# A change to a kernel

A Trainium2 kernel in Tile for eight cores. Each change is traced through the code before it is run; then its result is given, and at the end why.

## The inputs

From the reference program:

~~~python
D_MODEL = 2048
BATCH = 1
SEQ = 512
DEPTH = 1
D_MIX = D_MODEL
CHUNK = 128
SGU_GROUPS = 8
SGU_DIM = (D_MIX // 2) // SGU_GROUPS
SGU_WIDTH = SGU_GROUPS * SGU_DIM
HEAD_DIM = 64
N_Q_HEADS = (D_MIX // 2) // HEAD_DIM
N_KV_HEADS = 2
WINDOW = 128
ATTN_WIDTH = N_Q_HEADS * HEAD_DIM
KV_WIDTH = N_KV_HEADS * HEAD_DIM
IN_WIDTH = 2 * SGU_WIDTH + ATTN_WIDTH + 2 * KV_WIDTH
PEER_HEADS = 8
N_KEYS = 128
N_EXPERTS = N_KEYS * N_KEYS
PEER_TOPK = 16
D_QUERY = 256
EXPERT_BLOCK = 128
EPS = 1e-6
kernel_name = "hybrid_gmlp_swa_sink_peer_block"
_first_inputs = setup_float32
_narrow_inputs = setup_float32
_drawn_inputs = setup_float32
def setup_float32(seed: int = 0) -> dict:
    key = jax.random.key(0)
    ks = jax.random.split(key, 16)
    L = DEPTH
    def nrm(k, shape, scale):
        return jax.random.normal(k, shape, jnp.float32) * scale
    return {
        "x": nrm(ks[0], (BATCH, SEQ, D_MODEL), 1.0),
        "norm1_g": 1.0 + nrm(ks[1], (L, D_MODEL), 0.01),
        "w_in": nrm(ks[2], (L, D_MODEL, IN_WIDTH), D_MODEL ** -0.5),
        "sgu_ln_g": 1.0 + nrm(ks[3], (L, SGU_GROUPS, SGU_DIM), 0.01),
        "sgu_ln_b": nrm(ks[4], (L, SGU_GROUPS, SGU_DIM), 0.01),
        "w_spatial": nrm(ks[5], (L, SGU_GROUPS, CHUNK, CHUNK), CHUNK ** -0.5),
        "b_spatial": 1.0 + nrm(ks[6], (L, SGU_GROUPS, CHUNK), 0.01),
        "attn_sinks": nrm(ks[7], (L, N_Q_HEADS), 0.5),
        "w_out": nrm(ks[8], (L, D_MIX, D_MODEL), D_MIX ** -0.5),
        "norm2_g": 1.0 + nrm(ks[9], (L, D_MODEL), 0.01),
        "w_query": nrm(ks[10], (L, D_MODEL, PEER_HEADS * D_QUERY), D_MODEL ** -0.5),
        "sub_keys": nrm(ks[11], (L, 2, N_KEYS, D_QUERY // 2), (D_QUERY // 2) ** -0.5),
        "expert_down": nrm(ks[12], (L, N_EXPERTS, D_MODEL), D_MODEL ** -0.5),
        "expert_up": nrm(ks[13], (L, N_EXPERTS, D_MODEL), PEER_HEADS ** -0.5),
        "norm_f_g": 1.0 + nrm(ks[14], (D_MODEL,), 0.01),
    }
def setup_float32(seed=0):
    import zlib
    import numpy as np
    out = dict(_first_inputs(seed))
    spreads = {}
    factors = {}
    for name, (base, spread) in spreads.items():
        noise = np.random.default_rng([zlib.crc32(name.encode()), seed]).standard_normal(out[name].shape)
        drawn = base * np.exp(spread * noise) if base else spread * noise
        out[name] = __import__('jax').numpy.asarray(drawn.astype(out[name].dtype))
    for name, factor in factors.items():
        out[name] = (out[name] * factor).astype(out[name].dtype)
    return out
def setup_float32(seed=0):
    out = dict(_narrow_inputs(seed))
    wider = {'norm1_g': 4.32,
     'sgu_ln_g': 7.29,
     'sgu_ln_b': 7.58,
     'b_spatial': 5.83,
     'attn_sinks': 11.51,
     'norm2_g': 3.79,
     'norm_f_g': 6.27}
    for name, times in wider.items():
        mean = out[name].mean()
        out[name] = (mean + times * (out[name] - mean)).astype(out[name].dtype)
    return out
def setup_float32(seed=0):
    import zlib
    import numpy as np
    out = dict(_drawn_inputs(seed))
    spreads = {}
    factors = {}
    for name, (base, spread) in spreads.items():
        noise = np.random.default_rng([zlib.crc32(name.encode()), seed]).standard_normal(out[name].shape)
        drawn = base * np.exp(spread * noise) if base else spread * noise
        out[name] = __import__('jax').numpy.asarray(drawn.astype(out[name].dtype))
    for name, factor in factors.items():
        out[name] = (out[name] * factor).astype(out[name].dtype)
    return out
def setup_inputs():
    return {k: jnp.asarray(v).astype(jnp.bfloat16) for k, v in setup_float32(0).items()}
~~~

## The kernel

This version passes the check below. Parts that the changes do not touch are left out, as marked.

~~~python
from contextlib import ExitStack
import concourse.bass as bass
import concourse.tile as tile
from concourse import mybir
BF = mybir.dt.bfloat16
F32 = mybir.dt.float32
U32 = mybir.dt.uint32
ALU = mybir.AluOpType
ACTF = mybir.ActivationFunctionType
AX = mybir.AxisListType
ALL = ("core_a", "core_b", "hbm")
GROUPS = [list(range(8))]
EPS = 1e-6
NEG = -1e30
MARK = -3e38
ON_PE = (0, 1)
def input_shard_spec():
    return {
        "sgu_ln_g": (None, ALL, None),
        "sgu_ln_b": (None, ALL, None),
        "w_spatial": (None, ALL, None, None),
        "b_spatial": (None, ALL, None),
# ... lines 23 to 29 left out
def kernel(tc, ins, outs):
# ... lines 31 to 40 left out
    with es:
# ... lines 42 to 44 left out
        P = es.enter_context(tc.sbuf_pool(name="persist", bufs=1))
        PS = es.enter_context(tc.psum_pool(name="ps", bufs=1))
        def pg(shape=(128, 512), dt=F32, name="pg"):
            return PS.tile(list(shape), dt, name=name, tag="g", bufs=4)
        def pt(shape=(128, 1024), dt=BF, name="pt"):
            return PS.tile(list(shape), dt, name=name, tag="t", bufs=2)
        def pd(shape=(128, 1024), dt=BF, name="pd"):
            return PS.tile(list(shape), dt, name=name, tag="d", bufs=2)
        ident = P.tile([128, 128], BF, name="ident")
        blk1 = P.tile([128, 128], BF, name="blk1")
        half = P.tile([128, 1], F32, name="half")
        dT = [P.tile([128, 16, 128], BF, name=f"dT{i}") for i in range(16)]
        h2T = P.tile([128, 2, 8, 2, 256], BF, name="h2T")
        x2 = P.tile([128, 4, 256], BF, name="x2")
        gf = P.tile([128, 256], BF, name="gf")
        skT = P.tile([128, 2, 128], BF, name="skT")
        qTr = P.tile([128, 2, 512], BF, name="qTr")
        rbc2 = P.tile([128, 512], BF, name="rbc2")
        xt = P.tile([128, 4, 256], BF, name="xt")
        xr = P.tile([128, 2, 512], BF, name="xr")
        p1 = ExitStack()
        A = p1.enter_context(tc.sbuf_pool(name="p1", bufs=1))
        gsm = A.tile([16, 128], BF, name="gsm")
        wsp = A.tile([128, 128], BF, name="wsp")
        g2s = A.tile([1, 256], BF, name="g2s")
        bsp = A.tile([1, 128], BF, name="bsp")
        snk = A.tile([128, 2], BF, name="snk")
        lng = A.tile([128, 2, 128], BF, name="lng")
        sk = A.tile([128, 2, 128], BF, name="sk")
        wo = A.tile([128, 16, 256], BF, name="wo")
        xo = A.tile([128, 4, 256], BF, name="xo")
        wq = A.tile([128, 16, 256], BF, name="wq")
        dns = []
        dn_pool = []
        def load_dn():
            i = len(dns)
            if 3 <= i < 5:
                dn = dn_pool[0].tile([128, 2048], BF, name=f"dnx{i}")
            else:
                dn = P.tile([128, 2048], BF, name="dn", tag="dn", bufs=3)
            src = down_d[128 * i:128 * (i + 1), :]
            if i in ON_PE:
                nc.sync.dma_start(out=dn[:], in_=src)
            else:
                for e in range(4):
                    nc.sync.dma_start(out=dn[:, 512 * e:512 * (e + 1)],
                                      in_=src[32 * e:32 * (e + 1)].rearrange("a (g c) -> g a c", g=4))
            dns.append(dn)
        def dp_pe(i, hf):
            tp = pd(name="dp")
            v = dns[i][:].rearrange("e (p k) -> e k p", k=16)
            for k in range(8):
                nc.tensor.transpose(tp[:, 128 * k:128 * (k + 1)], v[:, 8 * hf + k], ident[:])
            return i, hf, tp
        def dp_ev(st, eng="a"):
            i, hf, tp = st
            dst = dT[i][:, 8 * hf:8 * hf + 8, :].rearrange("p k e -> p (k e)")
            if eng == "a":
                nc.scalar.copy(dst, tp[:])
            else:
                nc.vector.tensor_copy(dst, tp[:])
        def dpv(i, hf):
            v = dns[i][:].rearrange("p (e b k) -> p k e b", e=4, k=16)
            nc.vector.transpose(dT[i][:, 8 * hf:8 * hf + 8, :].rearrange("p k (e a) -> p k e a", e=4),
                                v[:, 8 * hf:8 * hf + 8])
        onef = A.tile([128, 128], F32, name="onef")
        oneb = A.tile([128, 128], BF, name="oneb")
        identf = A.tile([128, 128], F32, name="identf")
        mask = A.tile([128, 2, 256], BF, name="mask")
        kz = [A.tile([128, 512], BF, name=f"kz{h}") for h in range(2)]
        io_p = A.tile([128, 128], mybir.dt.int32, name="io_p")
        io_f = A.tile([128, 128], F32, name="io_f")
        g1T = A.tile([128, 16], F32, name="g1T")
        ss = A.tile([128, 4], F32, name="ss")
        rstd = A.tile([128, 4], F32, name="rstd")
        dg = A.tile([128, 4, 128], F32, name="dg")
        rbc1 = A.tile([128, 512], F32, name="rbc1")
        g2T = A.tile([128, 2], F32, name="g2T")
        wspT = A.tile([128, 128], BF, name="wspT")
        snf = A.tile([128, 2], F32, name="snf")
        vk = A.tile([128, 4, 192], BF, name="vk")
        vg = A.tile([128, 4, 128], BF, name="vg")
        qT = A.tile([128, 512], BF, name="qT")
        ut = A.tile([128, 512], BF, name="ut")
        uT = A.tile([128, 512], BF, name="uT")
        mx = A.tile([128, 2, 2, 2], F32, name="mx")
        nmx = A.tile([128, 2, 2, 2], F32, name="nmx")
        esk = A.tile([128, 2, 2, 2], F32, name="esk")
        den = A.tile([128, 2, 2, 2], F32, name="den")
        bst = A.tile([128, 4, 6], F32, name="bst")
        mv = A.tile([128, 4, 2], F32, name="mv")
        rs = A.tile([128, 4], F32, name="rs")
        vn = A.tile([128, 4, 128], BF, name="vn")
        aT = A.tile([128, 512], BF, name="aT")
        at = A.tile([128, 512], BF, name="at")
        gT = A.tile([128, 1], F32, name="gT")
        Cb = A.tile([128, 128], F32, name="Cb")
        rstd8 = A.tile([128, 4], F32, name="rstd8")
        p0 = ExitStack()
        A0 = p0.enter_context(tc.sbuf_pool(name="p0", bufs=1))
        xs = [A0.tile([128, 2048], BF, name="xs", tag="xs", bufs=4) for _ in range(4)]
        CH = ((0, 4), (4, 8), (8, 16))
        wi = [A0.tile([128, b - a, 512], BF, name=f"wi{a}") for a, b in CH]
        junk = A0.tile([128, 2048], BF, name="junk")
        xT = A0.tile([128, 16, 512], BF, name="xT")
        w_v = w_in.rearrange("(k p) c -> p k c", p=128)
        nc.scalar.dma_start(out=gsm[:], in_=ins["norm1_g"][0].rearrange("(k p) -> k p", p=128))
        def load_x(T):
            nc.sync.dma_start(out=xs[T][:], in_=x[128 * T:128 * (T + 1), :])
# ... lines 154 to 172 left out
        zero = A.tile([128, 512], BF, name="zero")
# ... lines 174 to 198 left out
        gfl = ins["norm_f_g"].rearrange("(c n) -> c n", c=8).unsqueeze(1).to_broadcast([8, 16, 256])
        def rsqrt(dst, src, scale):
            nc.gpsimd.tensor_scalar(out=dst, in0=src, scalar1=scale, scalar2=EPS, op0=ALU.mult, op1=ALU.add)
            nc.gpsimd.tensor_tensor(out=dst, in0=dst, in1=half[:, 0:1].to_broadcast([128, dst.shape[-1]]), op=ALU.pow)
        def keep_warm(n, warm=None):
            if warm is None:
                warm = pd((128, 512), F32, name="warm")
            for _ in range(n):
                nc.tensor.matmul(warm[:], zero[:, 0:128], zero[:], start=True, stop=True)
# ... lines 208 to 211 left out
        def xpose(T):
            for hf in range(2):
                tp = pt() if hf == 0 else pd()
                for k in range(8):
                    kk = hf * 8 + k
                    nc.tensor.transpose(tp[:, 128 * k:128 * (k + 1)], xs[T][:, 128 * kk:128 * (kk + 1)], ident[:])
                dst = xT[:, hf * 8:hf * 8 + 8, 128 * T:128 * (T + 1)]
                src = tp[:].rearrange("p (k t) -> p k t", k=8)
                if hf == 0:
                    nc.vector.tensor_copy(dst, src)
                else:
                    nc.scalar.copy(dst, src)
        def sumsq(T):
            nc.scalar.activation(out=junk[:], in_=xs[T][:], func=ACTF.Square, accum_out=ss[:, T:T + 1])
        def gain(c, k0=None, k1=None):
            for kk in range(k0 or CH[c][0], k1 or CH[c][1]):
                w = wi[c][:, kk - CH[c][0], :]
                nc.vector.tensor_scalar(out=w, in0=w, scalar1=g1T[:, kk:kk + 1], scalar2=None, op0=ALU.mult)
# ... lines 230 to 233 left out
        def proj(c, p, k0=0, k1=4):
            cs = slice(256 * p, 256 * p + 256)
            for k in range(k0, k1):
                kk = 4 * c + k
                wk_ = wi[min(c, 2)][:, kk - CH[min(c, 2)][0], :]
                wvk = wk_.rearrange("p (m z c) -> p m z c", m=2, z=2)
                for b in range(2):
                    T = 2 * p + b
                    nc.tensor.matmul(zn[p][:, b, :], xT[:, kk, 128 * T:128 * (T + 1)], wvk[:, :, 1, :],
                                     start=(kk == 0 and b == 0), stop=(kk == 15 and b == 1))
                nc.tensor.matmul(qu[p][:, 0, :], wk_[:, 256:384], xT[:, kk, cs], start=(kk == 0), stop=False)
                nc.tensor.matmul(qu[p][:, 1, :], wk_[:, 0:128], xT[:, kk, cs], start=False, stop=(kk == 15))
        xpose(0)
        xpose(1)
        sumsq(0)
        sumsq(1)
        gain(0)
        proj(0, 0)
        xpose(2)
        xpose(3)
        sumsq(2)
        sumsq(3)
        gain(1)
        proj(0, 1)
        proj(1, 0)
        proj(1, 1)
        gain(2, 8, 12)
        rsqrt(rstd[:], ss[:], 1.0 / 2048)
        nc.gpsimd.tensor_scalar(out=rstd8[:], in0=rstd[:], scalar1=0.125, scalar2=0.0, op0=ALU.mult, op1=ALU.add)
        nc.vector.tensor_tensor(out=dg[:], in0=identf[:].unsqueeze(1).to_broadcast([128, 4, 128]),
                                in1=rstd[:].unsqueeze(2).to_broadcast([128, 4, 128]), op=ALU.mult)
        gain(2, 12, 16)
        rbp = pt((128, 512), F32, name="rbp")
        nc.tensor.matmul(rbp[:], onef[:], dg[:].rearrange("p a b -> p (a b)"), start=True, stop=True)
        nc.scalar.copy(rbc1[:], rbp[:])
        proj(2, 0)
        smq = pt(name="smq")
        for d in range(2):
            nc.tensor.transpose(smq[:, 2 * d:2 * d + 1], g2s[:].rearrange("o (p d) -> o d p", d=2)[:, d], ident[0:1, 0:1])
        nc.tensor.transpose(smq[:, 4:5], lng[0:1, 0, :], ident[0:1, 0:1])
        nc.tensor.transpose(smq[:, 128:256], wsp[:], ident[:])
        nc.tensor.transpose(smq[:, 256:384], sk[:, 0, :], ident[:])
        nc.tensor.transpose(smq[:, 384:512], sk[:, 1, :], ident[:])
        nc.vector.tensor_copy(g2T[:], smq[:, 0:4:2])
        nc.vector.tensor_copy(gT[:], smq[:, 4:5])
        nc.vector.tensor_copy(wspT[:], smq[:, 128:256])
        nc.vector.tensor_copy(skT[:].rearrange("p a b -> p (a b)"), smq[:, 256:512])
        nc.vector.tensor_scalar(out=snf[:], in0=snk[:], scalar1=8.0, scalar2=None, op0=ALU.mult)
        proj(3, 0)
        def z_keys(p):
            for T in (2 * p, 2 * p + 1):
                nc.vector.tensor_scalar(out=vk[:, T, 64:192].rearrange("p (r c) -> p r c", r=2),
                                        in0=zn[p][:, T % 2, 128:192].unsqueeze(1).to_broadcast([128, 2, 64]),
                                        scalar1=rstd[:, T:T + 1], scalar2=None, op0=ALU.mult)
        def z_query(p):
            cs = slice(256 * p, 256 * p + 256)
            nc.vector.tensor_copy(qT[:, cs], qu[p][:, 0, :])
        def z_gelu(p):
            cs = slice(256 * p, 256 * p + 256)
            nc.vector.tensor_tensor(out=ut[:, cs], in0=qu[p][:, 1, :], in1=rbc1[:, cs], op=ALU.mult)
            for T in (2 * p, 2 * p + 1):
                nc.scalar.activation(out=vg[:, T, :], in_=zn[p][:, T % 2, 0:128], func=ACTF.Gelu, scale=rstd[:, T:T + 1])
            nc.scalar.activation(out=uT[:, cs], in_=ut[:, cs], func=ACTF.Gelu)
        def z_values(p):
            for T in (2 * p, 2 * p + 1):
                nc.scalar.activation(out=vk[:, T, 0:64], in_=zn[p][:, T % 2, 192:256], func=ACTF.Copy,
                                     scale=rstd[:, T:T + 1])
        def ln_stats(p):
            for T in (2 * p, 2 * p + 1):
                nc.vector.bn_stats(out=bst[:, T, :], in_=vg[:, T, :])
                nc.vector.bn_aggr(out=mv[:, T, :], in_=bst[:, T, :])
            rsqrt(rs[:, 2 * p:2 * p + 2], mv[:, 2 * p:2 * p + 2, 1], 1.0)
        def ln_apply(p):
            for T in (2 * p, 2 * p + 1):
                nc.vector.tensor_scalar(out=vn[:, T, :], in0=vg[:, T, :], scalar1=mv[:, T, 0:1], scalar2=rs[:, T:T + 1],
                                        op0=ALU.subtract, op1=ALU.mult)
        def keys(p):
            cs = slice(256 * p, 256 * p + 256)
            tk = pt((128, 256), name="tk")
            for b in range(2):
                nc.tensor.transpose(tk[:, 128 * b:128 * (b + 1)], vk[:, 2 * p + b, 64:192], ident[:])
            nc.vector.tensor_copy(kz[0][0:64, cs], tk[0:64, :])
            nc.scalar.copy(kz[1][64:128, cs], tk[64:128, :])
        scs = {}
        def scores(p):
            for h in range(2):
                sc = scs[p, h] = pg((128, 2, 256), name="sc")
                mk = mask[:] if p == 0 else mask[:, 1, :].unsqueeze(1).to_broadcast([128, 2, 256])
                nc.tensor.matmul(sc[:], ident[:], mk, start=True, stop=False)
                for b in range(2):
                    T = 2 * p + b
                    lo = 128 if T == 0 else 0
                    nc.tensor.matmul(sc[:, b, lo:256], qT[:, 128 * T:128 * (T + 1)],
                                     kz[h][:, 128 * T - 128 + lo:128 * T + 128], start=False, stop=(b == 1))
        sk8 = snf[:].unsqueeze(2).to_broadcast([128, 2, 2])
        def maxes(p):
            for h in range(2):
                nc.vector.tensor_reduce(out=mx[:, p, h, :], in_=scs[p, h][:], axis=AX.X, op=ALU.max)
            nc.vector.tensor_tensor(out=mx[:, p], in0=mx[:, p], in1=rstd[:, 2 * p:2 * p + 2].unsqueeze(1).to_broadcast([128, 2, 2]),
                                    op=ALU.mult)
            nc.vector.tensor_tensor(out=mx[:, p], in0=mx[:, p], in1=sk8, op=ALU.max)
            nc.vector.tensor_scalar(out=nmx[:, p], in0=mx[:, p], scalar1=-0.125, scalar2=None, op0=ALU.mult)
            nc.vector.tensor_tensor(out=esk[:, p], in0=sk8, in1=mx[:, p], op=ALU.subtract)
        pb = [A.tile([128, 2, 2, 256], BF, name=f"pb{p}") for p in range(2)]
        def exps(p):
            for h in range(2):
                for b in range(2):
                    T = 2 * p + b
                    nc.scalar.activation(out=pb[p][:, h, b, :], in_=scs[p, h][:, b, :], func=ACTF.Exp,
                                         scale=rstd8[:, T:T + 1], bias=nmx[:, p, h, b:b + 1],
                                         accum_out=den[:, p, h, b:b + 1])
            nc.scalar.activation(out=esk[:, p], in_=esk[:, p], func=ACTF.Exp, scale=0.125)
        def gated_mix(p):
            cs = slice(256 * p, 256 * p + 256)
            sp = pt((128, 256), F32, name="sp")
            for b in range(2):
                nc.tensor.matmul(sp[:, 128 * b:128 * (b + 1)], vn[:, 2 * p + b, :], wspT[:], start=(b == 0), stop=(b == 1))
            nc.vector.scalar_tensor_tensor(out=at[:, cs].rearrange("p (b t) -> p b t", b=2),
                                           in0=sp[:].rearrange("p (b t) -> p b t", b=2), scalar=gT[:],
                                           in1=Cb[:].unsqueeze(1).to_broadcast([128, 2, 128]), op0=ALU.mult, op1=ALU.add)
            nc.vector.tensor_tensor(out=aT[:, cs], in0=at[:, cs], in1=uT[:, cs], op=ALU.mult)
        def gated_send(p):
            ia = cc.remote_dma_broadcast_einops(aTf[p][:], aT[:, 256 * p:256 * p + 256], remote_sem=cc.sems[p],
                                                repeat="R p x -> S p R x")
            cc.wait_inc(cc.sems[p], ia, acquire=[aTf[p][:]])
        def att_norm(p):
            nc.vector.tensor_tensor(out=den[:, p], in0=den[:, p], in1=esk[:, p], op=ALU.add)
            nc.vector.reciprocal(den[:, p], den[:, p])
            tpp = pt((128, 2, 2, 2, 128), name="tpp")
            for h in range(2):
                for b in range(2):
                    nc.vector.tensor_scalar(out=pb[p][:, h, b, :], in0=pb[p][:, h, b, :], scalar1=den[:, p, h, b:b + 1],
                                            scalar2=None, op0=ALU.mult)
                    for s in range(2):
                        nc.tensor.transpose(tpp[:, h, b, s, :], pb[p][:, h, b, 128 * s:128 * (s + 1)], ident[:])
            return tpp
        def att_evac(tpp):
            pT = A.tile([128, 2, 2, 2, 128], BF, name="pT", tag="pT", bufs=2)
            nc.vector.tensor_copy(pT[:, 0], tpp[:, 0])
            nc.scalar.copy(pT[:, 1], tpp[:, 1])
            return pT
        def att_out(p, pT):
            ob = pt((128, 256), F32, name="ob")
            for h in range(2):
                for b in range(2):
                    T = 2 * p + b
                    ss_ = [1] if T == 0 else [0, 1]
                    for s in ss_:
                        nc.tensor.matmul(ob[64 * h:64 * h + 64, 128 * b:128 * (b + 1)], vk[:, T - 1 + s, 0:64],
                                         pT[:, h, b, s, :], start=(s == ss_[0]), stop=(s == 1))
            cs = slice(256 * p, 256 * (p + 1))
            nc.vector.tensor_copy(bT[:, cs], ob[:])
            ib = cc.remote_dma_broadcast_einops(bTf[p][:], bT[:, cs], remote_sem=cc.sems[2 + p], repeat="R p x -> S p R x")
            cc.wait_inc(cc.sems[2 + p], ib, acquire=[bTf[p][:]])
        z_keys(0)
        z_query(0)
# ... lines 390 to 410 left out
        A0 = p0.enter_context(tc.sbuf_pool(name="p0b", bufs=1))
        aTf = [A0.tile([128, 8, 256], BF, name=f"aTf{p}") for p in range(2)]
        bTf = [A0.tile([128, 8, 256], BF, name=f"bTf{p}") for p in range(2)]
        sq8 = [A0.tile([8, 256], F32, name=f"sq8{p}") for p in range(2)]
        C1 = ExitStack()
        cc = C1.enter_context(tc.collective(replica_groups=GROUPS, sems=8,
                                            shared_outs=[t[:] for t in aTf + bTf + sq8] + [h2T[:]]))
        dn_pool.append(A0)
        bT = A0.tile([128, 512], BF, name="bT")
        load_dn()
        load_dn()
        gated_send(0)
        keys(1)
# ... lines 424 to 426 left out
        h2l = [A0.tile([128, 2, 256], BF, name=f"h2l{p}") for p in range(2)]
        x2q = [A0.tile([128, 2, 256], BF, name=f"x2q{p}") for p in range(2)]
        ssr = [A0.tile([1, 256], F32, name=f"ssr{p}") for p in range(2)]
        xps = []
        def x_start(p):
            xps.append(pg((128, 2, 256), name="xp"))
            for d in range(2):
                for b in range(2):
                    nc.tensor.matmul(xps[p][:, d, 128 * b:128 * (b + 1)], xo[:, 2 * p + b, d:256:2], ident[:],
                                     start=(d == 0 and b == 0), stop=False)
        def x_part(p, z, ds=(0, 1)):
            for d in ds:
                for k in range(8):
                    nc.tensor.matmul(xps[p][:, d, :], wo[:, 8 * z + k, d:256:2], (aTf, bTf)[z][p][:, k, :],
                                     start=False, stop=(z == 1 and d == 1 and k == 7))
        def x_evac(p):
            cs = slice(256 * p, 256 * (p + 1))
            nc.vector.tensor_scalar(out=h2l[p][:, 0, :], in0=xps[p][:, 0, :], scalar1=g2T[:, 0:1], scalar2=None, op0=ALU.mult)
            nc.scalar.activation(out=h2l[p][:, 1, :], in_=xps[p][:, 1, :], func=ACTF.Copy, scale=g2T[:, 1:2])
            ih = cc.remote_dma_broadcast_einops(h2T[:, p].rearrange("p c d x -> p (c d x)"),
                                                h2l[p][:].rearrange("p d x -> p (d x)"),
                                                remote_sem=cc.sems[4 + p], repeat="R (i c) x -> S (R i) (c x)",
                                                sizes=dict(i=16, c=8))
            cc.wait_inc(cc.sems[4 + p], ih, acquire=[h2T[:, p]])
            nc.scalar.activation(out=x2q[p][:], in_=xps[p][:], func=ACTF.Square)
            nc.scalar.copy(xr[:, :, cs], xps[p][:])
        def x_sq(p):
            ssp = pt((1, 256), F32, name="ssp")
            for d in range(2):
                nc.tensor.matmul(ssp[:], oneb[:, 0:1], x2q[p][:, d, :], start=(d == 0), stop=(d == 1))
            nc.vector.tensor_copy(ssr[p][:], ssp[:])
            isq = cc.remote_dma_broadcast_einops(sq8[p][:], ssr[p][:], remote_sem=cc.sems[6 + p], repeat="R p x -> S (R p) x")
            cc.wait_inc(cc.sems[6 + p], isq, acquire=[sq8[p][:]])
        def x_trans(T):
            xtp = pt((128, 256), name="xtp")
            for d in range(2):
                nc.tensor.transpose(xtp[:, 128 * d:128 * (d + 1)], xr[:, d, 128 * T:128 * (T + 1)], ident[:])
            nc.scalar.copy(xt[:, T, :].rearrange("p (m d) -> p d m", d=2), xtp[:].rearrange("p (d m) -> p d m", d=2))
        qps = []
        def q_part(p, k0, k1):
            if k0 == 0:
                qps.append(pg((128, 2, 256), name="qp"))
            for kk in range(k0, k1):
                for s in range(2):
                    nc.tensor.matmul(qps[p][:, s, :], wq[:, kk, 128 * s:128 * (s + 1)], h2T[:, p, kk // 2, kk % 2, :],
                                     start=(kk == 0 and s == 0), stop=(kk == 15 and s == 1))
        r2c = [A0.tile([128, 2], F32, name=f"r2c{p}") for p in range(2)]
        dg2 = [A0.tile([128, 2, 128], F32, name=f"dg2{p}") for p in range(2)]
        def r2_col(p):
            r2p = pt((128, 2), F32, name="r2p")
            for b in range(2):
                nc.tensor.matmul(r2p[:, b:b + 1], sq8[p][:, 128 * b:128 * (b + 1)], onef[0:8, 0:1], start=True, stop=True)
            nc.vector.tensor_copy(r2c[p][:], r2p[:])
            rsqrt(r2c[p][:], r2c[p][:], 1.0 / 2048)
        def r2_row(p):
            nc.vector.tensor_tensor(out=dg2[p][:], in0=identf[:].unsqueeze(1).to_broadcast([128, 2, 128]),
                                    in1=r2c[p][:].unsqueeze(2).to_broadcast([128, 2, 128]), op=ALU.mult)
            rb2 = pt((128, 256), F32, name="rb2")
            nc.tensor.matmul(rb2[:], onef[:], dg2[p][:].rearrange("p a b -> p (a b)"), start=True, stop=True)
            nc.scalar.copy(rbc2[:, 256 * p:256 * p + 256], rb2[:])
        def q_evac(p):
            cs = slice(256 * p, 256 * p + 256)
            nc.vector.tensor_tensor(out=qTr[:, :, cs], in0=qps[p][:], in1=rbc2[:, cs].unsqueeze(1).to_broadcast([128, 2, 256]),
                                    op=ALU.mult)
        def h2_scale(p, c0=0, c1=8):
            for c in range(c0, c1):
                nc.vector.tensor_tensor(out=h2T[:, p, c], in0=h2T[:, p, c], op=ALU.mult,
                                        in1=rbc2[:, 256 * p:256 * p + 256].unsqueeze(1).to_broadcast([128, 2, 256]))
        tpp0 = att_norm(0)
        keep_warm(2)
        maxes(1)
        exps(1)
        x_start(0)
        x_start(1)
        pT0 = att_evac(tpp0)
        x_part(0, 0)
        att_out(0, pT0)
        ln_stats(1)
        tpp1 = att_norm(1)
        ln_apply(1)
        gated_mix(1)
        pT1 = att_evac(tpp1)
        att_out(1, pT1)
        gated_send(1)
        d0 = [dp_pe(0, 0), dp_pe(0, 1)]
        load_dn()
        dp_ev(d0[0])
        dp_ev(d0[1])
        dpv(2, 0)
        dpv(2, 1)
        dpv(3, 0)
        x_part(0, 1)
        x_evac(0)
        x_part(1, 0, (0,))
        x_sq(0)
        x_part(1, 0, (1,))
        dpv(3, 1)
        dpv(4, 0)
        x_part(1, 1)
        x_evac(1)
        keep_warm(2)
        x_sq(1)
        dpv(4, 1)
        dpv(5, 0)
        q_part(0, 0, 2)
        x_trans(0)
        q_part(0, 2, 4)
        x_trans(1)
        q_part(0, 4, 6)
        r2_col(0)
        dpv(5, 1)
        d1 = [dp_pe(1, 0), dp_pe(1, 1)]
        dp_ev(d1[0])
        load_dn()
        load_dn()
        q_part(0, 6, 14)
        r2_row(0)
        dp_ev(d1[1])
        q_part(0, 14, 16)
        q_evac(0)
        nc.vector.tensor_scalar(out=io_p[:], in0=io_p[:], scalar1=15, scalar2=None, op0=ALU.bitwise_and)
        nc.vector.tensor_copy(io_f[:], io_p[:])
        nc.vector.tensor_scalar(out=blk1[:], in0=io_f[:], scalar1=0.0, scalar2=None, op0=ALU.is_equal)
        h2_scale(0, 0, 3)
        q_part(1, 0, 2)
        x_trans(2)
        q_part(1, 2, 4)
        x_trans(3)
        r2_col(1)
        h2_scale(0, 3, 8)
        q_part(1, 4, 14)
        r2_row(1)
        q_part(1, 14, 16)
        q_evac(1)
        def down_tile(i, dp, mid=None):
            for kk in range(16):
                if kk == 8 and mid is not None:
                    mid()
                nc.tensor.matmul(dp[:], dT[i][:, kk, :], h2T[:, :, kk // 2, kk % 2, :], start=(kk == 0), stop=(kk == 15))
        dp0 = pg(name="dpm")
        down_tile(0, dp0)
        h2_scale(1)
        for _ in range(2):
            load_dn()
        C1.close()
        order.close()
        es.enter_context(tc.manual_schedule(engines={mybir.EngineType.PE, mybir.EngineType.DVE, mybir.EngineType.SP}))
        nc.gpsimd.dma_start(out=gf[:], in_=gfl)
        p0.close()
        p1.close()
        B = es.enter_context(tc.sbuf_pool(name="p2", bufs=1))
        gat = B.tile([128, 4, 16, 128], BF, name="gat")
        nc.vector.tensor_tensor(out=dp0[:, 256:512], in0=dp0[:, 256:512], in1=rbc2[:, 256:512], op=ALU.mult)
        nc.scalar.activation(out=gat[:, :, 0, :], in_=dp0[:].rearrange("p (q t) -> p q t", q=4), func=ACTF.Gelu)
        io_j = B.tile([128, 128], F32, name="io_j")
        iota = B.tile([128, 128, 8], BF, name="iota")
        nc.gpsimd.iota(io_j[:], pattern=[[1, 128]], base=0, channel_multiplier=0, allow_small_or_imprecise_dtypes=True)
        nc.gpsimd.tensor_copy(iota[:], io_j[:].unsqueeze(2).to_broadcast([128, 128, 8]))
        io16_ = B.tile([128, 16], BF, name="io16")
        nc.gpsimd.tensor_copy(io16_[:], io_j[:, 0:16])
        io16 = io16_[:]
        rcv = [B.tile([16, 8, 48], BF, name=f"rcv{q}") for q in range(4)]
        Gr = [B.tile([128, 8, 16, 16], BF, name=f"Gr{q}") for q in range(4)]
# ... lines 590 to 593 left out
        def route_c(q):
            rc3 = rc3s[q] = B.tile([16, 3, 8, 16], BF, name="rc3", tag="rc3", bufs=2)
            nc.vector.tensor_copy(rc3[:], rcv[q][:].rearrange("t r (c k) -> t c r k", c=3))
        def route_p(*qs):
            for q in qs:
                ptr = pt((128, 3, 16), name="ptr")
                for c in range(3):
                    nc.tensor.transpose(ptr[:, c, :], rc3s[q][:, c].rearrange("t r k -> t (r k)"), ident[0:16, 0:16])
                IJW = IJWs[q] = B.tile([128, 3, 16], BF, name="IJW", tag="IJW", bufs=4)
                nc.scalar.copy(IJW[:], ptr[:])
        def route_o(q, tb):
            IJW = IJWs[q]
            oA = B.tile([128, 128, 8], BF, name="oA", tag="oA", bufs=2)
            oB = B.tile([128, 128, 8], BF, name="oB", tag="oB", bufs=2)
            ohs[q, tb] = oA, oB
            def bc(c):
                return IJW[:, c, 8 * tb:8 * tb + 8].unsqueeze(1).to_broadcast([128, 128, 8])
            nc.vector.tensor_tensor(out=oA[:], in0=iota[:], in1=bc(0), op=ALU.is_equal)
            nc.vector.tensor_tensor(out=oB[:], in0=iota[:], in1=bc(1), op=ALU.is_equal)
            nc.vector.tensor_tensor(out=oA[:], in0=oA[:], in1=bc(2), op=ALU.mult)
        def route_g(q, tb):
            if tb == 0:
                Gss[q] = B.tile([128, 8, 16, 16], BF, name="Gs", tag="Gs", bufs=2)
            Gs = Gss[q]
            oA, oB = ohs[q, tb]
            for t4 in range(2):
                gp = pt((128, 512), F32, name="gp")
                for u in range(4):
                    nc.tensor.matmul(gp[:, 128 * u:128 * (u + 1)], oB[:, :, 4 * t4 + u], oA[:, :, 4 * t4 + u],
                                     start=True, stop=True)
                t0 = 8 * tb + 4 * t4
                nc.scalar.copy(Gs[:, :, :, t0:t0 + 4].rearrange("p s i t -> p t (s i)"),
                               gp[:].rearrange("p (t e) -> p t e", t=4))
            if tb == 0:
                return
            ig = cc.remote_dma_broadcast_einops(Gr[q][:].rearrange("p r i t -> p r (i t)"),
                                                Gs[:].rearrange("p s i t -> p s (i t)"),
                                                remote_sem=cc.sems[4 + q], rearrange="R p S x -> S p R x")
            cc.wait_inc(cc.sems[4 + q], ig, acquire=[Gr[q][:]])
        ix2 = cc.remote_dma_broadcast_einops(x2[:].rearrange("p q n -> p (q n)"), xt[:].rearrange("p q n -> p (q n)"),
                                             remote_sem=cc.sems[8], rearrange="R (S i) x -> S (R i) x", sizes=dict(i=16))
        cc.wait_inc(cc.sems[8], ix2, acquire=[x2[:]])
        ssb = B.tile([128, 4, 256], F32, name="ssb")
        for q in range(4):
            rsp = pt((128, 256), F32, name="rsp")
            for s in range(2):
                nc.tensor.matmul(rsp[:, 128 * s:128 * (s + 1)], qTr[:, s, 128 * q:128 * (q + 1)], skT[:, s, :],
                                 start=True, stop=True)
            nc.scalar.copy(ssb[:, q, :], rsp[:])
        def topk(q):
            v = B.tile([128, 2, 16], F32, name="v", tag="v", bufs=2)
            ix = B.tile([128, 2, 16], U32, name="ix", tag="ix", bufs=2)
            ixf = B.tile([128, 2, 16], BF, name="ixf", tag="ixf", bufs=2)
            for s in range(2):
                sv = ssb[:, q, 128 * s:128 * (s + 1)]
                wk = B.tile([128, 128], F32, name="wk", tag="wk", bufs=2)
                nc.vector.max(out=v[:, s, 0:8], in_=sv)
# ... lines 651 to 661 left out
            cd = B.tile([128, 16, 16], F32, name="cd", tag="cd", bufs=2)
            cw = B.tile([128, 256], F32, name="cw", tag="cw", bufs=2)
# ... lines 664 to 666 left out
            tv = B.tile([128, 16], F32, name="tv", tag="tv", bufs=2)
            ti = B.tile([128, 16], U32, name="ti", tag="ti", bufs=2)
# ... lines 669 to 678 left out
            nm = B.tile([128, 1], F32, name="nm", tag="nm", bufs=2)
            zs = B.tile([128, 1], F32, name="zs", tag="zs", bufs=2)
# ... lines 681 to 683 left out
            ab = B.tile([128, 2, 16], U32, name="ab", tag="ab", bufs=2)
            abf = B.tile([128, 2, 16], BF, name="abf", tag="abf", bufs=2)
# ... lines 686 to 691 left out
            pk = B.tile([128, 3, 16], BF, name="pk", tag="pk", bufs=2)
            ef = B.tile([128, 2, 16], F32, name="ef", tag="ef", bufs=2)
            ohs_ = []
            for s in range(2):
                oh = B.tile([128, 16, 16], BF, name="oh", tag="oh", bufs=4)
# ... lines 697 to 715 left out
        def zipped(*gens):
            gens = list(gens)
            while gens:
                gens = [g for g in gens if next(g, 1) is None]
        def expand(i):
            while len(dns) < min(16, i + 3):
                load_dn()
            dpv(i, 0)
            dpv(i, 1)
            load_up()
        up = [B.tile([128, 2048], BF, name=f"up{i}") for i in range(8)]
        up = [u[:] for u in up] + [dT[i][:].rearrange("p k e -> p (k e)") for i in range(8)]
        nup = [0]
        def load_up():
            i = nup[0]
            if i == 16:
                return
            nup[0] += 1
            nc.sync.dma_start(out=up[i], in_=up_d[128 * i:128 * (i + 1), :])
        def gate(q, i0, i1):
            gv = gat[:, q, i0:i1].rearrange("p i (r t) -> p i r t", r=8)
            nc.vector.tensor_tensor(out=gv, in0=gv, in1=Gr[q][:, :, i0:i1].rearrange("p r i t -> p i r t"), op=ALU.mult)
        ev = [(topk, 0, 1, {24: (6, 7)}), (expand, 8),
              (topk, 2, 3, {4: (9,), 9: (10,), 14: (11,), 20: (12,), 25: (13,)})]
        for e in ev:
            if e[0] is expand:
                expand(e[1])
                continue
            gens, n = [topk(e[1]), topk(e[2])], 0
            while gens:
                gens = [g for g in gens if next(g, 1) is None]
                n += 1
                for t in e[3].get(n, ()):
                    expand(t)
            if e[1] == 0:
                route_c(0)
                route_c(1)
        for i in range(1, 16):
            dp = pg(name="dpm")
            if i == 13:
                route_o(0, 0)
                expand(14)
                route_o(0, 1)
                expand(15)
                route_c(2)
                route_c(3)
                route_g(0, 0)
            if i == 14:
                route_g(0, 1)
            down_tile(i, dp, (lambda: route_p(0, 1)) if i == 11 else (lambda: route_p(2, 3)) if i == 15 else None)
            nc.scalar.activation(out=gat[:, :, i, :], in_=dp[:].rearrange("p (q t) -> p q t", q=4), func=ACTF.Gelu)
            if i >= 7:
                load_up()
# ... lines 769 to 773 left out
        y2 = B.tile([128, 4, 256], BF, name="y2")
        epst = B.tile([128, 1], F32, name="epst")
        nc.gpsimd.memset(epst[:], EPS)
        def gemm_up(q, banks, ns, i0, i1):
            for i in range(i0, i1):
                for n in ns:
                    nc.tensor.matmul(banks[n][:], gat[:, q, i, :], up[i][:, 512 * n:512 * (n + 1)],
                                     start=(i == 0), stop=(i == 15))
        def reduce_out(q, banks, ns):
            ys = dT[8 + q][:].rearrange("p k e -> p (k e)")
            for n in ns:
                if n % 2 == 0:
# ... lines 786 to 796 left out
        def finish_tile(q, sb):
            fg = dT[12 + q][:].rearrange("p k e -> p (k e)")
            x3 = B.tile([128, 256], F32, name="x3", tag="x3", bufs=1)
            s3 = B.tile([128, 1], F32, name="s3", tag="s3", bufs=2)
            s3b = B.tile([128, 1], BF, name="s3b", tag="s3b", bufs=2)
            jk3 = B.tile([128, 256], BF, name="jk3", tag="jk3", bufs=1)
            fo = B.tile([128, 256], BF, name="fo", tag="fo", bufs=2)
# ... lines 804 to 816 left out
        def banks_for(q):
            return [pg(name="yb") if q % 2 == 0 else (pt if n % 2 == 0 else pd)((128, 512), F32, name="yb2")
                    for n in range(4)]
# ... lines 820 to 847 left out
~~~

## The check

Each version is built for the chip and then run in the instruction-level simulator with its race detector on. The run must end, and the outputs must be finite and agree with the reference within bounds. A version can fail by a data race, a semaphore race, a deadlock, NaN or inf, wrong values, a read of memory that it has not written, or a refusal by the build. The simulator fills memory that was never written with NaN and refuses most reads of bytes that still belong to an earlier tile. Tile gives a tile its slot at its first write; tiles of one tag take their slots in the order in which the code first writes them, while other ready work may be reordered; a deadlock over slots is found when the kernel is built.

## Change 1, to the kernel above

~~~diff
--- before.py
+++ after.py
@@ -117,7 +117,7 @@
         g1T = A.tile([128, 16], F32, name="g1T")
         ss = A.tile([128, 4], F32, name="ss")
         rstd = A.tile([128, 4], F32, name="rstd")
-        dg = A.tile([128, 4, 128], F32, name="dg")
+        dg = A.tile([128, 4, 128], BF, name="dg")
         rbc1 = A.tile([128, 512], F32, name="rbc1")
         g2T = A.tile([128, 2], F32, name="g2T")
         wspT = A.tile([128, 128], BF, name="wspT")
@@ -257,14 +257,13 @@
         proj(0, 1)
         proj(1, 0)
         proj(1, 1)
-        gain(2, 8, 12)
         rsqrt(rstd[:], ss[:], 1.0 / 2048)
         nc.gpsimd.tensor_scalar(out=rstd8[:], in0=rstd[:], scalar1=0.125, scalar2=0.0, op0=ALU.mult, op1=ALU.add)
-        nc.vector.tensor_tensor(out=dg[:], in0=identf[:].unsqueeze(1).to_broadcast([128, 4, 128]),
-                                in1=rstd[:].unsqueeze(2).to_broadcast([128, 4, 128]), op=ALU.mult)
-        gain(2, 12, 16)
+        for T in range(4):
+            nc.vector.tensor_scalar(out=dg[:, T, :], in0=ident[:], scalar1=rstd[:, T:T + 1], scalar2=None, op0=ALU.mult)
+        gain(2)
         rbp = pt((128, 512), F32, name="rbp")
-        nc.tensor.matmul(rbp[:], onef[:], dg[:].rearrange("p a b -> p (a b)"), start=True, stop=True)
+        nc.tensor.matmul(rbp[:], oneb[:], dg[:].rearrange("p a b -> p (a b)"), start=True, stop=True)
         nc.scalar.copy(rbc1[:], rbp[:])
         proj(2, 0)
         smq = pt(name="smq")
@@ -367,10 +366,13 @@
                     for s in range(2):
                         nc.tensor.transpose(tpp[:, h, b, s, :], pb[p][:, h, b, 128 * s:128 * (s + 1)], ident[:])
             return tpp
-        def att_evac(tpp):
+        def att_evac(tpp, both=True):
             pT = A.tile([128, 2, 2, 2, 128], BF, name="pT", tag="pT", bufs=2)
-            nc.vector.tensor_copy(pT[:, 0], tpp[:, 0])
-            nc.scalar.copy(pT[:, 1], tpp[:, 1])
+            if both:
+                nc.vector.tensor_copy(pT[:, 0], tpp[:, 0])
+                nc.scalar.copy(pT[:, 1], tpp[:, 1])
+            else:
+                nc.vector.tensor_copy(pT[:], tpp[:])
             return pT
         def att_out(p, pT):
             ob = pt((128, 256), F32, name="ob")
@@ -429,27 +431,28 @@
         ssr = [A0.tile([1, 256], F32, name=f"ssr{p}") for p in range(2)]
         xps = []
         def x_start(p):
-            xps.append(pg((128, 2, 256), name="xp"))
+            xps.append([pg((128, 256), name="xp") for _ in range(2)])
             for d in range(2):
                 for b in range(2):
-                    nc.tensor.matmul(xps[p][:, d, 128 * b:128 * (b + 1)], xo[:, 2 * p + b, d:256:2], ident[:],
-                                     start=(d == 0 and b == 0), stop=False)
-        def x_part(p, z, ds=(0, 1)):
-            for d in ds:
-                for k in range(8):
-                    nc.tensor.matmul(xps[p][:, d, :], wo[:, 8 * z + k, d:256:2], (aTf, bTf)[z][p][:, k, :],
-                                     start=False, stop=(z == 1 and d == 1 and k == 7))
+                    nc.tensor.matmul(xps[p][d][:, 128 * b:128 * (b + 1)], xo[:, 2 * p + b, d:256:2], ident[:],
+                                     start=(b == 0), stop=False)
+        def x_part(p, z, d):
+            for k in range(8):
+                nc.tensor.matmul(xps[p][d][:], wo[:, 8 * z + k, d:256:2], (aTf, bTf)[z][p][:, k, :],
+                                 start=False, stop=(z == 1 and k == 7))
         def x_evac(p):
             cs = slice(256 * p, 256 * (p + 1))
-            nc.vector.tensor_scalar(out=h2l[p][:, 0, :], in0=xps[p][:, 0, :], scalar1=g2T[:, 0:1], scalar2=None, op0=ALU.mult)
-            nc.scalar.activation(out=h2l[p][:, 1, :], in_=xps[p][:, 1, :], func=ACTF.Copy, scale=g2T[:, 1:2])
+            nc.vector.tensor_scalar(out=h2l[p][:, 0, :], in0=xps[p][0][:], scalar1=g2T[:, 0:1], scalar2=None, op0=ALU.mult)
+            nc.scalar.activation(out=h2l[p][:, 1, :], in_=xps[p][1][:], func=ACTF.Copy, scale=g2T[:, 1:2])
             ih = cc.remote_dma_broadcast_einops(h2T[:, p].rearrange("p c d x -> p (c d x)"),
                                                 h2l[p][:].rearrange("p d x -> p (d x)"),
                                                 remote_sem=cc.sems[4 + p], repeat="R (i c) x -> S (R i) (c x)",
                                                 sizes=dict(i=16, c=8))
             cc.wait_inc(cc.sems[4 + p], ih, acquire=[h2T[:, p]])
-            nc.scalar.activation(out=x2q[p][:], in_=xps[p][:], func=ACTF.Square)
-            nc.scalar.copy(xr[:, :, cs], xps[p][:])
+            for d in range(2):
+                nc.scalar.activation(out=x2q[p][:, d, :], in_=xps[p][d][:], func=ACTF.Square)
+            for d in range(2):
+                nc.scalar.copy(xr[:, d, cs], xps[p][d][:])
         def x_sq(p):
             ssp = pt((1, 256), F32, name="ssp")
             for d in range(2):
@@ -470,20 +473,15 @@
                 for s in range(2):
                     nc.tensor.matmul(qps[p][:, s, :], wq[:, kk, 128 * s:128 * (s + 1)], h2T[:, p, kk // 2, kk % 2, :],
                                      start=(kk == 0 and s == 0), stop=(kk == 15 and s == 1))
-        r2c = [A0.tile([128, 2], F32, name=f"r2c{p}") for p in range(2)]
-        dg2 = [A0.tile([128, 2, 128], F32, name=f"dg2{p}") for p in range(2)]
-        def r2_col(p):
-            r2p = pt((128, 2), F32, name="r2p")
-            for b in range(2):
-                nc.tensor.matmul(r2p[:, b:b + 1], sq8[p][:, 128 * b:128 * (b + 1)], onef[0:8, 0:1], start=True, stop=True)
-            nc.vector.tensor_copy(r2c[p][:], r2p[:])
-            rsqrt(r2c[p][:], r2c[p][:], 1.0 / 2048)
+        r2s = [A0.tile([128, 256], F32, name=f"r2s{p}") for p in range(2)]
+        epsa = A0.tile([128, 1], F32, name="epsa")
+        nc.gpsimd.memset(epsa[:], EPS)
         def r2_row(p):
-            nc.vector.tensor_tensor(out=dg2[p][:], in0=identf[:].unsqueeze(1).to_broadcast([128, 2, 128]),
-                                    in1=r2c[p][:].unsqueeze(2).to_broadcast([128, 2, 128]), op=ALU.mult)
             rb2 = pt((128, 256), F32, name="rb2")
-            nc.tensor.matmul(rb2[:], onef[:], dg2[p][:].rearrange("p a b -> p (a b)"), start=True, stop=True)
-            nc.scalar.copy(rbc2[:, 256 * p:256 * p + 256], rb2[:])
+            nc.tensor.matmul(rb2[:], onef[0:8, :], sq8[p][:], start=True, stop=True)
+            nc.scalar.activation(out=r2s[p][:], in_=rb2[:], func=ACTF.Sqrt, scale=1.0 / 2048, bias=epsa[:])
+            nc.vector.reciprocal(r2s[p][:], r2s[p][:])
+            nc.vector.tensor_copy(rbc2[:, 256 * p:256 * p + 256], r2s[p][:])
         def q_evac(p):
             cs = slice(256 * p, 256 * p + 256)
             nc.vector.tensor_tensor(out=qTr[:, :, cs], in0=qps[p][:], in1=rbc2[:, cs].unsqueeze(1).to_broadcast([128, 2, 256]),
@@ -497,87 +495,72 @@
         maxes(1)
         exps(1)
         x_start(0)
-        x_start(1)
-        pT0 = att_evac(tpp0)
-        x_part(0, 0)
+        pT0 = att_evac(tpp0, False)
+        x_part(0, 0, 0)
         att_out(0, pT0)
+        x_part(0, 0, 1)
         ln_stats(1)
         tpp1 = att_norm(1)
+        x_start(1)
         ln_apply(1)
-        gated_mix(1)
         pT1 = att_evac(tpp1)
         att_out(1, pT1)
+        gated_mix(1)
         gated_send(1)
         d0 = [dp_pe(0, 0), dp_pe(0, 1)]
         load_dn()
         dp_ev(d0[0])
         dp_ev(d0[1])
         dpv(2, 0)
+        x_part(0, 1, 0)
+        x_part(0, 1, 1)
+        x_evac(0)
+        x_part(1, 0, 0)
+        x_sq(0)
+        x_part(1, 0, 1)
         dpv(2, 1)
         dpv(3, 0)
-        x_part(0, 1)
-        x_evac(0)
-        x_part(1, 0, (0,))
-        x_sq(0)
-        x_part(1, 0, (1,))
+        x_part(1, 1, 0)
+        x_part(1, 1, 1)
+        x_evac(1)
+        x_trans(0)
+        x_trans(1)
+        x_sq(1)
+        d1 = [dp_pe(1, 0), dp_pe(1, 1)]
+        load_dn()
+        load_dn()
         dpv(3, 1)
         dpv(4, 0)
-        x_part(1, 1)
-        x_evac(1)
-        keep_warm(2)
-        x_sq(1)
         dpv(4, 1)
-        dpv(5, 0)
-        q_part(0, 0, 2)
-        x_trans(0)
-        q_part(0, 2, 4)
-        x_trans(1)
-        q_part(0, 4, 6)
-        r2_col(0)
-        dpv(5, 1)
-        d1 = [dp_pe(1, 0), dp_pe(1, 1)]
+        q_part(0, 0, 4)
+        r2_row(0)
         dp_ev(d1[0])
-        load_dn()
-        load_dn()
-        q_part(0, 6, 14)
-        r2_row(0)
         dp_ev(d1[1])
-        q_part(0, 14, 16)
+        q_part(0, 4, 16)
         q_evac(0)
-        nc.vector.tensor_scalar(out=io_p[:], in0=io_p[:], scalar1=15, scalar2=None, op0=ALU.bitwise_and)
-        nc.vector.tensor_copy(io_f[:], io_p[:])
-        nc.vector.tensor_scalar(out=blk1[:], in0=io_f[:], scalar1=0.0, scalar2=None, op0=ALU.is_equal)
         h2_scale(0, 0, 3)
         q_part(1, 0, 2)
         x_trans(2)
         q_part(1, 2, 4)
         x_trans(3)
-        r2_col(1)
+        q_part(1, 4, 6)
+        r2_row(1)
         h2_scale(0, 3, 8)
-        q_part(1, 4, 14)
-        r2_row(1)
-        q_part(1, 14, 16)
+        q_part(1, 6, 16)
         q_evac(1)
-        def down_tile(i, dp, mid=None):
-            for kk in range(16):
-                if kk == 8 and mid is not None:
-                    mid()
-                nc.tensor.matmul(dp[:], dT[i][:, kk, :], h2T[:, :, kk // 2, kk % 2, :], start=(kk == 0), stop=(kk == 15))
-        dp0 = pg(name="dpm")
-        down_tile(0, dp0)
-        h2_scale(1)
         for _ in range(2):
             load_dn()
         C1.close()
         order.close()
         es.enter_context(tc.manual_schedule(engines={mybir.EngineType.PE, mybir.EngineType.DVE, mybir.EngineType.SP}))
+        nc.vector.tensor_scalar(out=io_p[:], in0=io_p[:], scalar1=15, scalar2=None, op0=ALU.bitwise_and)
+        nc.vector.tensor_copy(io_f[:], io_p[:])
+        nc.vector.tensor_scalar(out=blk1[:], in0=io_f[:], scalar1=0.0, scalar2=None, op0=ALU.is_equal)
         nc.gpsimd.dma_start(out=gf[:], in_=gfl)
         p0.close()
         p1.close()
         B = es.enter_context(tc.sbuf_pool(name="p2", bufs=1))
         gat = B.tile([128, 4, 16, 128], BF, name="gat")
-        nc.vector.tensor_tensor(out=dp0[:, 256:512], in0=dp0[:, 256:512], in1=rbc2[:, 256:512], op=ALU.mult)
-        nc.scalar.activation(out=gat[:, :, 0, :], in_=dp0[:].rearrange("p (q t) -> p q t", q=4), func=ACTF.Gelu)
         io_j = B.tile([128, 128], F32, name="io_j")
         iota = B.tile([128, 128, 8], BF, name="iota")
         nc.gpsimd.iota(io_j[:], pattern=[[1, 128]], base=0, channel_multiplier=0, allow_small_or_imprecise_dtypes=True)
@@ -634,12 +617,23 @@
                                              remote_sem=cc.sems[8], rearrange="R (S i) x -> S (R i) x", sizes=dict(i=16))
         cc.wait_inc(cc.sems[8], ix2, acquire=[x2[:]])
         ssb = B.tile([128, 4, 256], F32, name="ssb")
-        for q in range(4):
-            rsp = pt((128, 256), F32, name="rsp")
-            for s in range(2):
-                nc.tensor.matmul(rsp[:, 128 * s:128 * (s + 1)], qTr[:, s, 128 * q:128 * (q + 1)], skT[:, s, :],
-                                 start=True, stop=True)
-            nc.scalar.copy(ssb[:, q, :], rsp[:])
+        def route_s(*qs):
+            for q in qs:
+                rsp = pt((128, 256), F32, name="rsp")
+                for s in range(2):
+                    nc.tensor.matmul(rsp[:, 128 * s:128 * (s + 1)], qTr[:, s, 128 * q:128 * (q + 1)], skT[:, s, :],
+                                     start=True, stop=True)
+                nc.scalar.copy(ssb[:, q, :], rsp[:])
+        def down_tile(i, dp, mid={}):
+            for kk in range(16):
+                if kk in mid:
+                    mid[kk]()
+                nc.tensor.matmul(dp[:], dT[i][:, kk, :], h2T[:, :, kk // 2, kk % 2, :], start=(kk == 0), stop=(kk == 15))
+        dp0 = pg(name="dpm")
+        down_tile(0, dp0, {4: lambda: route_s(0, 1), 12: lambda: route_s(2, 3)})
+        h2_scale(1)
+        nc.vector.tensor_tensor(out=dp0[:, 256:512], in0=dp0[:, 256:512], in1=rbc2[:, 256:512], op=ALU.mult)
+        nc.scalar.activation(out=gat[:, :, 0, :], in_=dp0[:].rearrange("p (q t) -> p q t", q=4), func=ACTF.Gelu)
         def topk(q):
             v = B.tile([128, 2, 16], F32, name="v", tag="v", bufs=2)
             ix = B.tile([128, 2, 16], U32, name="ix", tag="ix", bufs=2)
@@ -762,7 +756,7 @@
                 route_g(0, 0)
             if i == 14:
                 route_g(0, 1)
-            down_tile(i, dp, (lambda: route_p(0, 1)) if i == 11 else (lambda: route_p(2, 3)) if i == 15 else None)
+            down_tile(i, dp, {11: {8: lambda: route_p(0, 1)}, 15: {8: lambda: route_p(2, 3)}}.get(i, {}))
             nc.scalar.activation(out=gat[:, :, i, :], in_=dp[:].rearrange("p (q t) -> p q t", q=4), func=ACTF.Gelu)
             if i >= 7:
                 load_up()
~~~

### Trace

**Step 1. The hunks in order.**
- `dg` goes from F32 to BF. It is built by four `tensor_scalar` calls from `ident`, the `rbp` matmul takes `oneb`, and `gain(2)` becomes one call.
- `att_evac` gains `both`; with False a single VectorE copy moves `pT`.
- `xps[p]` becomes two `g` tiles of (128, 256). `x_start`, `x_part` and `x_evac` are indexed by `d`.
- `r2_col`, `r2c` and `dg2` go. `r2s` and `epsa` come, and `r2_row` sums, takes Sqrt and reciprocal.
- The main sequence is reordered: `x_start(1)`, `gated_mix(1)`, `x_trans`, `dp_pe(1, ·)`, `load_dn` and the `dpv` calls. `keep_warm(2)` goes and the `blk1` lines move past `order.close()`.
- `down_tile` and `dp0` move after `ssb`; `route_s` wraps the `rsp` loop; `mid` becomes a dict.

**Step 2. `dg` in bf16.** `rstd` is written by `rsqrt(rstd[:], ss[:], 1.0 / 2048)` before the loop. Each trip T = 0..3 writes `dg[:, T, :]` with a [128, 1] F32 scalar, legal on VectorE. The matmul has both operands bf16: 128 by 128 against 128 by 512, F32 out, 2 KiB, one bank. Each output column sums one nonzero term, so the only loss is one bf16 rounding of `rstd`. The lines that fill `oneb` are left out (174 to 198 is a gap); its use in `x_sq` shows it is meant as ones. `gain(2)` runs kk = 8..15, the same eight as before, ahead of `proj(2, 0)`.

**Step 3. The split `xps`: does a start flag wipe a sibling?** For p = 0, d = 0: b = 0 has `start=(b == 0)` True and clears that bank; b = 1 finds clear bits in columns 128..255 and overwrites. `x_part` adds with start False, k = 0..7, and stops at z = 1, k = 7. For d = 1 the same happens in another bank, as PSUM tiles are padded to a bank. No group shares a bank, so the skill's PSUM rule on two `first_mm` groups is not touched.

**Step 4. Slots of tag `g`, four of them.** The four `sc` tiles hold them. `x_start(0)` takes the two of `scs[0, ·]`, whose readers `maxes(0)` and `exps(0)` come earlier in the left-out part. `x_start(1)` takes those of `scs[1, ·]`, read by `maxes(1)` and `exps(1)`, both ahead in the code. `q_part(0, 0, 4)` and `q_part(1, 0, 2)` take the two `xps[0]` banks after `x_evac(0)`, and `dp0` takes one of `xps[1]`, after `x_evac(1)`. No tile waits for a later one.

**Step 5. Slots of tags `t` and `d`, two each.** The order in `t` is tpp0, ob0, tpp1, ob1, sp1, ssp0, xtp0, xtp1, ssp1, rb2. Each has its evacuation before the tile two further on: tpp0 is copied in `att_evac(tpp0, False)` before tpp1, and ob0 goes to `bT` before ob1. In `d`, `dp_pe(1, 0)` and `dp_pe(1, 1)` reuse the slots of `d0`, which `dp_ev(d0[0])` and `dp_ev(d0[1])` empty earlier. No cycle.

**Step 6. Cross-core sends.** `x_part(1, 0, 0)` needs `aTf[1]`, sent by `gated_send(1)`, which stands before it. `x_part(1, 1, 0)` needs `bTf[1]`, sent in `att_out(1)`, also before. Moving `gated_mix(1)` behind `att_out(1)` swaps two sends that use `cc.sems[1]` and `cc.sems[3]`, which are distinct.

**Step 7. `r2_row`.** `onef[0:8, :]` is 8 by 128 and `sq8[p]` 8 by 256, so every partition gets the sum over 8 cores: [128, 256] F32. Sqrt has scale 1/2048 and bias `epsa`, which `nc.gpsimd.memset(epsa[:], EPS)` writes. The reciprocal then gives what `r2_col` and the diagonal gave. `rbc2` is written before `q_evac` and `h2_scale`. Any name left behind? `r2c` and `dg2` have no printed reader left.

**Step 8. `down_tile(0)` later.** `h2T` and `rbc2` are in the persistent pool. `h2_scale(0, 0, 3)` and `h2_scale(0, 3, 8)` scale p = 0 before it; p = 1 is unscaled, `h2_scale(1)` follows, and `dp0[:, 256:512]` is multiplied by `rbc2[:, 256:512]`. At kk = 4 `route_s(0, 1)` and at kk = 12 `route_s(2, 3)` write `ssb` through `rsp` tiles in `t` banks, before any `topk`. `mid` for i = 11 and 15 keeps kk = 8. The moved `blk1` lines still stand before `p1.close()`, so `io_p` and `io_f` are alive.

**Step 9. The `dpv` calls: is every `dT[i]` still written?** Each `dT[i]` needs two halves. `dT[0]` comes from `d0`, `dT[1]` from `d1`. In the new sequence the calls are `dpv(2, 0)`, `dpv(2, 1)`, `dpv(3, 0)`, `dpv(3, 1)`, `dpv(4, 0)`, `dpv(4, 1)`. The old `dpv(5, 0)` and `dpv(5, 1)` are on minus lines and no plus line brings them back.

Does a later `expand` cover 5? `ev` is unchanged: `{24: (6, 7)}`, `(expand, 8)`, then 9, 10, 11, 12, 13; the loop adds 14 and 15. The number 5 is in none of them. The gaps are unchanged text from a version that expanded 5 in the removed lines; a second expansion there would have been redundant.

**Step 10. Does another writer reach `dT[5]` first?** `up[13]` aliases `dT[5]`. Before the loop, `expand` runs for 6, 7, 8, 9, 10, 11, 12, 13: eight `load_up` calls, i = 0..7, all in the real `up` tiles. In the loop, `load_up` comes only with `if i >= 7` or in `expand(14)` at i = 13. At i = 5 `nup[0]` is 8, so nothing has written `dT[5]`. `down_tile(5, dp)` then reads `dT[5][:, kk, :]` for kk = 0..15: all 16 slices unwritten. Block 5 of the `down_d` rows stays in its `dn` buffer unread; the slot itself is free for `dn8`, so no stall hides the fault.

**Step 11. Remaining.** `finish_tile`, `input_shard_spec`, `reduce_out` and `topk` are partly left out and are not judged. SBUF growth is 4 bytes for `epsa` against savings in `dg` and `r2c`.

**Step 12. Weighing.** The one fault found holds on every schedule: the matmuls of trip i = 5 read a persistent tile that no instruction has written before. NaN would spread through `gat[:, :, 5, :]` if the read were let through, but the unwritten read is met first. The forecast is a failure by a read of memory never written.

Verdict before the run: it reads memory that it has not written, or goes out of bounds (chance of passing: 3 in 100).

### Result

The version read memory that it had not written, or went out of bounds.

~~~text
concourse.bass_interp.WorkerFailure: Worker process crashed during simulation: 1 (exit code 1), 2 (exit code 1), 3 (exit code 1), 4 (exit code 1), 5 (exit code 1), 6 (exit code 1), 7 (exit code 1), 8 (exit code 1)
Worker 1 raised RuntimeError: Attempt to read data for sbuf tensor dT5_112 (id: 14) accessed memory that's uninitialized
(The other workers' errors are in this exception's `raised`, and on stderr.)
~~~

## Trying a fix

Steps 9 and 10 already found this fault. The message's `dT5_112` is the tile `dT[5]`, named `dT5`, which lost both halves with `dpv(5, 0)` and `dpv(5, 1)`. A repair must write both before `down_tile(5, dp)`.

~~~diff
--- before.py
+++ after.py
@@ -533,4 +533,6 @@
         dpv(4, 0)
         dpv(4, 1)
+        dpv(5, 0)
+        dpv(5, 1)
         q_part(0, 0, 4)
         r2_row(0)
~~~

Blocks 0 to 15 then each have both halves written once. Block 5 was loaded by the `load_dn()` after `d0`, into the buffer that the block 0 transposes freed, and its new readers stand before the load of block 8 that reuses it, so no slot cycle appears. `load_up` counts and memory totals stay the same. What remains is a fault hidden behind this one, in the reordered sends, the Sqrt path or left-out lines; steps 2 to 8 found none. Chance of passing: 90 in 100.

The patched version passed the check.

The run confirms that block 5 lacked its transposes and that nothing hidden behind it fails in the simulator; the patched version was not run on a chip. The patch cures the fault, since real data now fills both halves. By the code (not run), the pair could also stand after `q_evac(1)`, before the last two loads. That block 5 is loaded by the `load_dn()` after `d0`, and block 8 by the first of the last two loads, rests on left-out lines, since the first loads are not printed. No hunk was tested alone.

## Why change 1 failed

The check refuses most reads of memory that the program has not written, these matmuls' read of `dT[5]` among them. Before the change, two direct transposes standing ahead of `q_part(0, 6, 14)` met that rule for block 5. The `ev` table begins at 6 and relied on them.

A chip would be harmed as well, by the code (not run): the matmuls would use leftover SBUF contents in place of the transposed block, and the result would be wrong.

The trace in hindsight. Step 9 decided it by listing the expansions, and step 10 ruled out the alias. Both recount correctly, except that step 10's "only" leaves out `expand(15)`, which also calls `load_up` at i = 13; that comes after i = 5 and changes nothing.

Step 6 is false where it says that the move "swaps two sends". `gated_mix` sends nothing; both versions call `att_out(1)` before `gated_send(1)`.

Step 11 is false where it says "SBUF growth is 4 bytes for `epsa`". `r2s` also adds two tiles of 1024 bytes a partition, 2048 in all, which equals the removed `dg2`; the total still shrinks.

Step 2 on the filling of `oneb`, and step 4 on `maxes(0)` and `exps(0)`, rest on left-out lines. The patched version passed with the rest of the change in place, which settles in the simulator the doubts on bank slots, the sends and the new `r2_row`.

To carry over. When a change removes per-index calls that fill a set of tiles, list every index from the first to the last across the remaining calls and the schedule tables, and check each has a writer before its reader.
